# A change to a kernel

A Trainium2 kernel in Tile for eight cores. Each change is traced through the code before it is run; then its result is given, and at the end why.

## The inputs

From the reference program:

~~~python
D_MODEL = 1024
BATCH = 1
SEQ = 256
DEPTH = 1
DEC_BATCH = 1
DEC_SEQ = 256
PAST_LEN = 128
N_MOD = 6
D_SGU = D_MODEL
CHUNK = 128
SGU_HEADS = D_SGU // 128
SGU_HEAD_DIM = D_SGU // SGU_HEADS
D_POOL = D_MODEL
POOL_WINDOWS = (2, 4, 8, 16)
POOL_GROUPS = len(POOL_WINDOWS)
POOL_GROUP_DIM = D_POOL // POOL_GROUPS
N_BRANCH = 2
D_IN = 2 * D_SGU + D_POOL + N_BRANCH * D_MODEL
N_GROUPS = 4
EXPERTS_PER_GROUP = 8
N_EXPERTS = N_GROUPS * EXPERTS_PER_GROUP
TOP_K = 2
D_EXPERT = D_MODEL // 2
EXPERT_BLOCK = 128
ALPHA = (2.0 * DEPTH) ** 0.25
BETA = (8.0 * DEPTH) ** -0.25
LN_EPS = 1e-5
kernel_name = "hybrid_sgu_pool_hmoe_encoder"
_drawn_inputs = setup_float32
def setup_float32(seed: int = 0) -> dict:
    key = jax.random.key(0)
    ks = jax.random.split(key, 32)
    def nrm(k, shape, scale):
        return jax.random.normal(k, shape, jnp.float32) * scale
    L, D = DEPTH, D_MODEL
    return {
        "x_prompt": nrm(ks[0], (BATCH, SEQ, D), 1.0),
        "x_sample": nrm(ks[1], (DEC_BATCH, DEC_SEQ, D), 1.0),
        "c_prompt": nrm(ks[2], (BATCH, D), 1.0),
        "c_sample": nrm(ks[3], (DEC_BATCH, D), 1.0),
        "w_mod": nrm(ks[4], (L, D, N_MOD * D), 0.5 * D ** -0.5),
        "b_mod": nrm(ks[5], (L, N_MOD * D), 0.01),
        "w_in": nrm(ks[6], (L, D, D_IN), D ** -0.5),
        "b_in": nrm(ks[7], (L, D_IN), 0.01),
        "w_spatial": nrm(ks[8], (L, SGU_HEADS, CHUNK, CHUNK), CHUNK ** -0.5),
        "b_spatial": 1.0 + nrm(ks[9], (L, SGU_HEADS, CHUNK), 0.1),
        "sgu_g": 1.0 + nrm(ks[10], (L, D_SGU), 0.05),
        "sgu_b": nrm(ks[11], (L, D_SGU), 0.01),
        "w_pool": nrm(ks[12], (L, POOL_GROUPS, POOL_GROUP_DIM, POOL_GROUP_DIM), POOL_GROUP_DIM ** -0.5),
        "pool_scale": 1.0 + nrm(ks[13], (L, D_POOL), 0.05),
        "w_branch_a": nrm(ks[14], (L, D_SGU, D), D_SGU ** -0.5),
        "w_branch_b": nrm(ks[15], (L, D_POOL, D), D_POOL ** -0.5),
        "w_out": nrm(ks[16], (L, D, D), BETA * D ** -0.5),
        "ln1_g": 1.0 + nrm(ks[17], (L, D), 0.05),
        "ln1_b": nrm(ks[18], (L, D), 0.01),
        "w_router_group": nrm(ks[19], (L, D, N_GROUPS), D ** -0.5),
        "b_router_group": nrm(ks[20], (L, N_GROUPS), 0.01),
        "w_router_expert": nrm(ks[21], (L, D, N_EXPERTS), D ** -0.5),
        "b_router_expert": nrm(ks[22], (L, N_EXPERTS), 0.01),
        "w_exp_gate": nrm(ks[23], (L, N_EXPERTS, D, D_EXPERT), D ** -0.5),
        "w_exp_up": nrm(ks[24], (L, N_EXPERTS, D, D_EXPERT), D ** -0.5),
        "w_exp_down": nrm(ks[25], (L, N_EXPERTS, D_EXPERT, D), BETA * D_EXPERT ** -0.5),
        "ln2_g": 1.0 + nrm(ks[26], (L, D), 0.05),
        "ln2_b": nrm(ks[27], (L, D), 0.01),
    }
def setup_float32(seed=0):
    import zlib
    import numpy as np
    out = dict(_drawn_inputs(seed))
    spreads = {}
    factors = {'b_mod': 8.0,
     'b_in': 8.0,
     'b_spatial': 8.0,
     'sgu_g': 22.994,
     'sgu_b': 64.0,
     'pool_scale': 8.0,
     'ln1_b': 5.219,
     'b_router_group': 57.491,
     'b_router_expert': 51.264,
     'ln2_b': 6.241}
    for name, (base, spread) in spreads.items():
        noise = np.random.default_rng([zlib.crc32(name.encode()), seed]).standard_normal(out[name].shape)
        drawn = base * np.exp(spread * noise) if base else spread * noise
        out[name] = __import__('jax').numpy.asarray(drawn.astype(out[name].dtype))
    for name, factor in factors.items():
        out[name] = (out[name] * factor).astype(out[name].dtype)
    return out
def setup_inputs():
    return {k: jnp.asarray(v).astype(jnp.bfloat16) for k, v in setup_float32(0).items()}
~~~

## The kernel

This version passes the check below. Parts that the changes do not touch are left out, as marked.

~~~python
import numpy as np
import ml_dtypes
import concourse.bass as bass
from concourse import mybir
BF = mybir.dt.bfloat16
F32 = mybir.dt.float32
U32 = mybir.dt.uint32
I32 = mybir.dt.int32
ALU = mybir.AluOpType
ACT = mybir.ActivationFunctionType
AX = mybir.AxisListType
GROUPS = [list(range(8))]
ALL = ("core_a", "core_b", "hbm")
ALPHA = 2.0 ** 0.25
EPS = 1e-5
CAP = 128
SLOTS = 4 * CAP
NMIN = 32
LIM = CAP
def input_shard_spec():
    return {
        "x_prompt": (None, ALL, None),
# ... lines 23 to 32 left out
    }
def _consts():
    p = np.arange(128)
    ident = np.eye(128, dtype=np.float32)
    pair = 0.5 * (p[:, None] % 64 == p[None, :] % 64)
    tri = p[:, None] < p[None, :]
    onesh = np.ones((128, 128), np.float32)
    c1 = np.concatenate([ident, pair, tri, onesh], axis=1).astype(ml_dtypes.bfloat16)
    mt = np.zeros((4, 256, 256), np.float32)
    for gi, w in enumerate((2, 4, 8, 16)):
        for t in range(256):
            lo = max(t - w // 2, 0)
# ... lines 45 to 49 left out
def kernel(tc, ins, outs):
    nc = tc.nc
    PE, DVE, AC, POOL, SP = nc.tensor, nc.vector, nc.scalar, nc.gpsimd, nc.sync
# ... lines 53 to 55 left out
    mt_d = nc.inline_tensor(mt_np, "const_mt")
    import contextlib
    es = contextlib.ExitStack()
    with es:
        es.enter_context(tc.manual_schedule(engines={
            mybir.EngineType.PE, mybir.EngineType.DVE, mybir.EngineType.Activation, mybir.EngineType.Pool, mybir.EngineType.SP}))
        sb = es.enter_context(tc.tile_pool(name="sb", bufs=1))
        psp = es.enter_context(tc.tile_pool(name="ps", bufs=1, space=bass.MemoryType.PSUM))
        SHARE = dict(
            o2="P1", ow="R", x2="R2", y2="R2x", st2="R3",
            xs2="R2x", hT="R3", mT="P2",
            xrec="A", frec="A", dall="C", xg="C", fs="C", aall="D", oh="D", y="D",
            wmod="WM", h2all="WM", win="W2", orec="W2", wout="WO", wlast="WO",
            wpl="P1", h2T="P1", wpT="P2", stm="P2", tA="R", r1="R", r2="R", tB="R2", h2f="R2",
            wbb="R3", iota_s="R3", wba="R4", x1="R4", wpb="R5", wrow="R5", xn="S1", h2b="S1",
            dT="S3", mg="S3", zp="S4", aT="S4", xs="S2", o="S2",
        )
        def T(shape, dt=F32, name=None):
            return sb.tile(list(shape), dt, name=name, tag=SHARE.get(name, name))
        def PS(name, dt=F32, shape=None, tag="ps", bufs=8):
            return psp.tile(shape or ([128, 512] if dt == F32 else [128, 1024]), dt, name=name, tag=tag, bufs=bufs)
        F16 = mybir.dt.float16
        cT = T([128, 2], BF, "cT")
        xt = T([128, 512], BF, "xt")
        c1 = T([128, 512], BF, "c1")
        wmod = T([128, 6144], BF, "wmod")
        ones1 = T([1, 128], BF, "ones1")
        DVE.memset(ones1[:], 1.0)
        actw = T([1, 128], F32, "actw")
        zeros1 = T([1, 128], BF, "zeros1")
        DVE.memset(zeros1[:], 0.0)
        SP.dma_start(out=cT[:, 0:1], in_=ins["c_prompt"].rearrange("o p -> p o"))
        SP.dma_start(out=cT[:, 1:2], in_=ins["c_sample"].rearrange("o p -> p o"))
        for h in range(2):
            for s, nm in enumerate(("x_prompt", "x_sample")):
                (AC if h == 0 else POOL).dma_start(out=xt[h * 64 + s * 32 : h * 64 + s * 32 + 32, :], in_=ins[nm][0, :, h * 512 : (h + 1) * 512])
        AC.dma_start(out=c1[:], in_=c1_d[:, :])
        AC.activation(actw[:], ones1[:], ACT.Gelu_apprx_tanh)
        for i in range(2):
            SP.dma_start(out=wmod[:, 1024 * i : 1024 * i + 1024], in_=ins["w_mod"][0, :, 1024 * i : 1024 * i + 1024])
        win = T([128, 5, 8, 128], BF, "win")
        winv = ins["w_in"][0].rearrange("(k p) (m c) -> m p k c", p=128, m=5)
        def load_win(m, n=4):
            w = 8 // n
            return [SP.dma_start(out=win[:, m, w * i : w * i + w], in_=winv[m][:, w * i : w * i + w, bass.ds(pid * 128, 128)]) for i in range(n)]
        rows = T([64, 128], BF, "rows")
        SP.dma_start(out=rows[0:48, :], in_=ins["b_mod"][0].rearrange("(a b) -> a b", b=128))
        SP.dma_start(out=rows[48:53, :], in_=ins["b_in"][0].rearrange("(m c) -> m c", m=5)[:, bass.ds(pid * 128, 128)])
        SP.dma_start(out=rows[53:61, :], in_=ins["pool_scale"][0].rearrange("(a b) -> a b", b=128))
        rv = T([1, 384], BF, "rv")
        SP.dma_start(out=rv[:, 256:384], in_=ins["b_spatial"][0])
        SP.dma_start(out=rv[:, 0:128], in_=ins["b_in"][0:1, bass.ds(1024 + pid * 128, 128)])
        SP.dma_start(out=rv[:, 128:256], in_=ins["b_in"][0:1, bass.ds(2048 + pid * 128, 128)])
        wsp = T([128, 128], BF, "wsp")
        sgb = T([128, 2, 128], BF, "sgb")
        mt = T([128, 2, 256], BF, "mt")
        wpl = T([128, 4, 2, 256], BF, "wpl")
        wbb = T([128, 8, 128], BF, "wbb")
        wba = T([128, 8, 128], BF, "wba")
        wout = T([128, 8, 1024], BF, "wout")
        lnp = T([128, 4, 512], BF, "lnp")
        wrg = T([128, 2, 16], BF, "wrg")
        wre = T([128, 2, 128], BF, "wre")
        rbr = T([1, 36], BF, "rbr")
        wg, wu, wd = [], [], []
        for e in range(4):
            wg.append(T([128, 2, 4, 512], BF, f"wg{e}")[:])
            if e < 3:
                wu.append(T([128, 2, 4, 512], BF, f"wu{e}")[:])
                wd.append(T([128, 4, 1024], BF, f"wd{e}")[:])
        held = {}
        def later_loads_1():
            r = load_win(0) + load_win(3) + load_win(4)
            SP.dma_start(out=mt[:], in_=mt_d[bass.ds(pid // 2, 1)].rearrange("g p a t -> p (g a) t"))
            SP.dma_start(out=wsp[:], in_=ins["w_spatial"][0, 0])
            SP.dma_start(out=sgb[:, 0], in_=ins["sgu_g"][0:1, :].broadcast_to([128, 128]))
            SP.dma_start(out=sgb[:, 1], in_=ins["sgu_b"][0:1, :].broadcast_to([128, 128]))
            for i in range(8):
                SP.dma_start(out=wmod[:, 2048 + 512 * i : 2560 + 512 * i], in_=ins["w_mod"][0, :, 2048 + 512 * i : 2560 + 512 * i])
            for g in range(4):
                SP.dma_start(out=wpl[:, g], in_=ins["w_pool"][0, g].rearrange("(a p) c -> p a c", p=128))
            for w_, nm in ((wbb, "w_branch_b"), (wba, "w_branch_a")):
                for i in range(4):
                    SP.dma_start(out=w_[:, 2 * i : 2 * i + 2], in_=ins[nm][0].rearrange("(k p) c -> p k c", p=128)[:, 2 * i : 2 * i + 2])
            SP.dma_start(out=wrg[:], in_=ins["w_router_group"][0].rearrange("(h p j) c -> p h (j c)", p=128, j=4))
            SP.dma_start(out=wre[:], in_=ins["w_router_expert"][0].rearrange("(h p j) c -> p h (j c)", p=128, j=4))
            SP.dma_start(out=rbr[:, 0:4], in_=ins["b_router_group"][0:1, :])
            SP.dma_start(out=rbr[:, 4:36], in_=ins["b_router_expert"][0:1, :])
            for k in range(8):
                for c in range(2):
                    SP.dma_start(out=wout[:, k, c * 512 : c * 512 + 512], in_=ins["w_out"][0, k * 128 : (k + 1) * 128, c * 512 : c * 512 + 512])
            for i, nm in enumerate(("ln1_g", "ln1_b", "ln2_g", "ln2_b")):
                for h in range(2):
                    SP.dma_start(out=lnp[h * 64 : (h + 1) * 64, i], in_=ins[nm][0:1, h * 512 : (h + 1) * 512].broadcast_to([64, 512]))
            for e in range(4):
                held[e] = load_gu(wg[e], "w_exp_gate", e)
                if e < 3:
                    load_gu(wu[e], "w_exp_up", e)
                    load_dn(wd[e], e)
            return r
        def load_gu(t_, nm, e):
            v = ins[nm][0][bass.ds(pid + 8 * e, 1)].rearrange("e (h p j) f -> p (e h) (j f)", p=128, j=4)
            tv = t_.rearrange("p h j f -> p h (j f)")
            w = 512 if e == 0 else 1024
            return [SP.dma_start(out=tv[:, h, a : a + w], in_=v[:, h, a : a + w]) for h in range(2) for a in range(0, 2048, w)]
        def load_dn(t_, e):
            v = ins["w_exp_down"][0][bass.ds(pid + 8 * e, 1)].rearrange("e (p c) f -> p (e c f)", c=4)
            tv = t_.rearrange("p c f -> p (c f)")
            w = 512 if e == 0 else 1024
            for a in range(0, 4096, w):
                SP.dma_start(out=tv[:, a : a + w], in_=v[:, a : a + w])
        xrec = T([128, 2, 8, 8, 32], BF, "xrec")
        mod1_rec = T([128, 8, 32], F32, "mod1_rec")
        mod2_rec = T([128, 8, 64], F32, "mod2_rec")
        vrec = T([128, 8, 8], F32, "vrec")
        dall = T([128, 8, 512], BF, "dall")
        aall = T([128, 8, 512], BF, "aall")
        mrec = T([128, 8, 64], BF, "mrec")
        recs = [xrec, mod1_rec, mod2_rec, vrec, dall, aall, mrec]
        es1 = contextlib.ExitStack()
        cc = es1.enter_context(
            tc.collective(replica_groups=GROUPS, shared_outs=[t[:] for t in recs], sems=len(recs) + 1, stream="c1"))
        X_X, X_M1, X_M2, X_V, X_D, X_A, X_MG, X_X2 = range(8)
        def allgather(cc, i, dst, src):
            inc = cc.remote_dma_broadcast_einops(dst, src, remote_sem=cc.sems[i], repeat="R p f -> S p R f")
            cc.wait_inc(cc.sems[i], inc, acquire=[dst])
        def alltoall(cc, i, dst, src):
            inc = cc.remote_dma_broadcast_einops(dst, src, remote_sem=cc.sems[i], rearrange="R p S f -> S p R f")
            cc.wait_inc(cc.sems[i], inc, acquire=[dst])
        ident = c1[:, 0:128]
        tri = c1[:, 256:384]
# ... lines 187 to 195 left out
        sg = [T([128, 4, CAP], BF, f"sg{i}") for i in range(2)]
        up = [T([128, 4, CAP], BF, f"up{i}") for i in range(2)]
# ... lines 198 to 214 left out
        POOL.iota(iota_s[:], pattern=[[1, SLOTS]], base=0, channel_multiplier=0, allow_small_or_imprecise_dtypes=True)
        def warm(n):
            pz = PS("pz")
            for i in range(n):
                PE.matmul(pz[:], ident, c1[:], start=True, stop=True)
        nm_ = T([128, 1], F32, "nm_")
        def nmean2():
            return nm_[:]
        def pair_stats(src, nm, between=None, st=None):
            pm = PS(nm + "_pm")
            PE.matmul(pm[:, 0:2], ones1f[:], epsr[:], start=True, stop=False)
            if st is None:
                st = T([128, 6], F32, nm + "_st")
                DVE.bn_stats(out=st[:], in_=src)
            mv = T([128, 2], F32, nm + "_mv")
            DVE.bn_aggr(out=mv[:], in_=st[:])
            PE.matmul(pm[:, 0:2], pairf[:], mv[:], start=False, stop=True)
            if between is not None:
                between()
            mean = T([128, 2], F32, nm + "_mean")
            DVE.tensor_copy(out=mean[:], in_=pm[:, 0:2])
            dm = T([128, 1], F32, nm + "_dm")
            DVE.tensor_tensor(out=dm[:], in0=mv[:, 0:1], in1=mean[:, 0:1], op=ALU.subtract)
            var = T([128, 1], F32, nm + "_var")
            DVE.scalar_tensor_tensor(out=var[:], in0=dm[:], scalar=dm[:], in1=mean[:, 1:2], op0=ALU.mult, op1=ALU.add)
            rstd = T([128, 1], F32, nm + "_rstd")
            if between is not None:
                DVE.tensor_scalar(out=nm_[:], in0=mean[:, 0:1], scalar1=-1.0, scalar2=None, op0=ALU.mult)
            POOL.tensor_tensor(out=rstd[:], in0=var[:], in1=mhalf[:, 0:1], op=ALU.pow)
            return mean[:, 0:1], rstd[:]
        th = T([128, 2], F32, "th")
        AC.activation(th[:], cT[:], ACT.Tanh, scale=0.5)
        sc_f = T([128, 2], F32, "sc_f")
        silc = T([128, 2], BF, "silc")
        DVE.scalar_tensor_tensor(out=sc_f[:], in0=th[:], scalar=1.0, in1=cT[:], op0=ALU.add, op1=ALU.mult)
        DVE.tensor_scalar(out=silc[:], in0=sc_f[:], scalar1=0.5, scalar2=None, op0=ALU.mult)
        AC.copy(pairf[:], c1[:, 128:256])
        pm1 = PS("mod1_ps")
        for m in range(16):
            PE.matmul(pm1[:, 2 * m : 2 * m + 2], wmod[:, m * 128 : (m + 1) * 128], silc[:], start=True, stop=True)
        mean0, rstd0 = pair_stats(xt[:], "l0")
        part1 = T([128, 32], F32, "part1")
        AC.copy(part1[:], pm1[:, 0:32])
        allgather(cc, X_M1, mod1_rec[:], part1[:])
        xn = T([128, 512], BF, "xn")
        DVE.tensor_scalar(out=xn[:], in0=xt[:], scalar1=mean0, scalar2=rstd0, op0=ALU.subtract, op1=ALU.mult)
        pcol = PS("pcol", BF)
        PE.transpose(pcol[:, 0:61], rows[0:61, :], c1[0:61, 0:61])
        pxt = PS("pxt", BF)
        for j in range(4):
            PE.transpose(pxt[:, j * 128 : (j + 1) * 128], xn[:, j * 128 : (j + 1) * 128], ident)
        xnT = T([128, 2, 8, 32], BF, "xnT")
        DVE.tensor_copy(out=xnT[:].rearrange("p s c t -> p c s t"), in_=pxt[:, 0:512].rearrange("p (c s t) -> p c s t", c=8, s=2))
        col = T([128, 61], F32, "col")
        p1 = AC.copy(col[:], pcol[:, 0:61])
        for d in load_win(1, 2) + load_win(2, 2):
            tc.add_manual_dep(d.ins, p1.ins.name, mybir.DependencyInfo(mybir.DependencyClass.Sync, mybir.DependencyReason.DATA), reason="order")
        bcol = T([128, 2], F32, "bcol")
        AC.mul(bcol[:], col[:, 51:53], 0.5)
        mod1f = T([128, 16, 2], F32, "mod1f")
        DVE.tensor_reduce(out=mod1f[:].rearrange("p a b -> p (a b)"), in_=mod1_rec[:].rearrange("p r c -> p c r"), axis=AX.X, op=ALU.add)
        mod1 = T([128, 2, 2, 8], BF, "mod1")
        for i in range(2):
            for h in range(2):
                DVE.tensor_tensor(out=mod1[:, i].rearrange("p s (j h) -> p h j s", h=2)[:, h], in0=mod1f[:, i * 8 + 4 * h : i * 8 + 4 * h + 4],
                                  in1=col[:, i * 8 + 4 * h : i * 8 + 4 * h + 4].unsqueeze(2).broadcast_to([128, 4, 2]), op=ALU.add)
        xs = T([128, 2, 8, 32], BF, "xs")
        for s in range(2):
            scv = mod1[:, 1, s].unsqueeze(2).broadcast_to([128, 8, 32])
            shv = mod1[:, 0, s].unsqueeze(2).broadcast_to([128, 8, 32])
            DVE.scalar_tensor_tensor(out=xs[:, s], in0=scv, scalar=1.0, in1=xnT[:, s], op0=ALU.add, op1=ALU.mult)
            last = DVE.tensor_tensor(out=xs[:, s], in0=xs[:, s], in1=shv, op=ALU.add)
            allgather(cc, X_X if s == 0 else X_X2, xrec[:, s].rearrange("p r c t -> p r (c t)"), xs[:, s].rearrange("p c t -> p (c t)"))
        DVE.tensor_copy(out=identf[:], in_=ident)
        DVE.tensor_copy(out=ident16[:], in_=ident)
        for d in later_loads_1():
            tc.add_manual_dep(d.ins, last.ins.name, mybir.DependencyInfo(mybir.DependencyClass.Sync, mybir.DependencyReason.DATA), reason="order")
        warm(10)
        gv = T([128, 4, 128], BF, "gv")
        zp = T([128, 4, 128], BF, "zp")
        vst = T([128, 4, 6], F32, "vst")
        vmv = T([128, 4, 2], F32, "vmv")
        for t in range(4):
            ps = PS("pvp")
            for k in range(8):
                for c in range(4):
                    PE.matmul(ps[32 * c : 32 * c + 32, 0:256], xrec[:, t // 2, 4 * (t % 2) + c, 2 * (k % 4) + k // 4, :], win[:, 1:3, k, :], start=(k == 0), stop=False,
                              tile_position=(0, 32 * c))
            for c in range(4):
                PE.matmul(ps[32 * c : 32 * c + 32, 0:256], ones1[:, 0:32], rv[:, 0:256], start=False, stop=True, tile_position=(0, 32 * c))
# ... lines 305 to 310 left out
        gt = T([128, 2, 512], BF, "gt")
        def proj(m):
            ps = PS("pug")
            for s in range(2):
                for k in range(8):
                    PE.matmul(ps[:, s * 256 : (s + 1) * 256], win[:, m, k], xrec[:, s, :, 2 * (k % 4) + k // 4, :], start=(k == 0), stop=(k == 7))
            if m == 0:
                AC.activation(uT[:], ps[:], ACT.Gelu_apprx_tanh, bias=col[:, 48:49])
            else:
                AC.activation(gt[:, m - 3], ps[:], ACT.Tanh, bias=bcol[:, m - 3 : m - 2], scale=0.5)
# ... lines 321 to 326 left out
        DVE.tensor_copy(out=dT[:], in_=pd[:])
# ... lines 328 to 331 left out
        DVE.tensor_copy(out=wsT[:], in_=pws[:, 0:128])
# ... lines 333 to 341 left out
        DVE.tensor_reduce(out=mu[:], in_=vr[:, :, :, 0].rearrange("p r t -> p t r"), axis=AX.X, op=ALU.add)
        DVE.tensor_scalar(out=mu[:], in0=mu[:], scalar1=0.125, scalar2=None, op0=ALU.mult)
        dmu = T([128, 8, 4], F32, "dmu")
        DVE.tensor_tensor(out=dmu[:], in0=vr[:, :, :, 0], in1=mu[:].unsqueeze(1).broadcast_to([128, 8, 4]), op=ALU.subtract)
        DVE.tensor_tensor(out=dmu[:], in0=dmu[:], in1=dmu[:], op=ALU.mult)
        DVE.tensor_tensor(out=dmu[:], in0=dmu[:], in1=vr[:, :, :, 1], op=ALU.add)
        rs = T([128, 4], F32, "rs")
        DVE.tensor_reduce(out=rs[:], in_=dmu[:].rearrange("p r t -> p t r"), axis=AX.X, op=ALU.add)
        DVE.tensor_scalar(out=rs[:], in0=rs[:], scalar1=0.125, scalar2=EPS, op0=ALU.mult, op1=ALU.add)
# ... lines 351 to 355 left out
        DVE.tensor_tensor(out=vln[:], in0=vln[:], in1=sgb[:, 0].unsqueeze(1).broadcast_to([128, 4, 128]), op=ALU.mult)
        DVE.tensor_tensor(out=vln[:], in0=vln[:], in1=sgb[:, 1].unsqueeze(1).broadcast_to([128, 4, 128]), op=ALU.add)
# ... lines 358 to 362 left out
        DVE.tensor_tensor(out=aT[:], in0=pmx[:], in1=uT[:], op=ALU.mult)
# ... lines 364 to 386 left out
        DVE.scalar_tensor_tensor(out=tB[:], in0=gt[:, 1], scalar=1.0, in1=pB[:], op0=ALU.add, op1=ALU.mult)
        mod2f = T([128, 32, 2], F32, "mod2f")
        DVE.tensor_reduce(out=mod2f[:].rearrange("p a b -> p (a b)"), in_=mod2_rec[:].rearrange("p r c -> p c r"), axis=AX.X, op=ALU.add)
        DVE.tensor_tensor(out=mod2f[:], in0=mod2f[:], in1=col[:, 16:48].unsqueeze(2).broadcast_to([128, 32, 2]), op=ALU.add)
        mod2 = T([128, 32, 2], BF, "mod2")
        DVE.tensor_scalar(out=mod2[:, 0:8], in0=mod2f[:, 0:8], scalar1=0.5, scalar2=None, op0=ALU.mult)
        DVE.tensor_copy(out=mod2[:, 8:32], in_=mod2f[:, 8:32])
        DVE.tensor_scalar(out=mod2[:, 16:24], in0=mod2f[:, 16:24], scalar1=1.0, scalar2=None, op0=ALU.add)
        modb = T([128, 4, 512], BF, "modb")
        def bc_mod(i):
            pb = PS("pmb")
            for j in range(4):
                for c in range(4):
                    h, q = c // 2, c % 2
                    PE.matmul(pb[c * 32 : c * 32 + 32, j * 128 : (j + 1) * 128], mod2[:, i * 8 + h * 4 + j, q : q + 1].broadcast_to([128, 32]), ident,
                              start=True, stop=True, tile_position=(0, 32 * c))
            AC.copy(modb[:, i], pb[:])
        pA = PS("pA")
        for k in range(8):
            PE.matmul(pA[:], wba[:, k], aall[:, k], start=(k == 0), stop=(k == 7))
        tA = T([128, 512], BF, "tA")
        DVE.scalar_tensor_tensor(out=tA[:], in0=gt[:, 0], scalar=1.0, in1=pA[:], op0=ALU.add, op1=ALU.mult)
        mg = T([128, 8, 2, 32], BF, "mg")
        DVE.tensor_tensor(out=mg[:].rearrange("p r s t -> p s r t"), in0=tA[:].rearrange("p (s r t) -> p s r t", s=2, r=8),
                          in1=tB[:].rearrange("p (s r t) -> p s r t", s=2, r=8), op=ALU.add)
        alltoall(cc, X_MG, mrec[:], mg[:].rearrange("p r s t -> p r (s t)"))
        es1.close()
        for i in range(4):
            bc_mod(i)
        pt = PS("pt")
        for k in range(8):
            for h in range(2):
                PE.matmul(pt[h * 64 : (h + 1) * 64, :], mrec[:, k], wout[:, k, h * 512 : (h + 1) * 512], start=(k == 0), stop=(k == 7),
                          tile_position=(0, 64 * h))
        wlast = T([128, 2, 4096], BF, "wlast")
        wu.append(wlast[:, 0].rearrange("p (h j f) -> p h j f", h=2, j=4))
        wd.append(wlast[:, 1].rearrange("p (c f) -> p c f", c=4))
        load_gu(wu[3], "w_exp_up", 3)
        load_dn(wd[3], 3)
        h2all = T([128, 4, 1024], BF, "h2all")
        grec = T([128, 4, 32], F32, "grec")
        frec = T([128, 2, 8, 256], BF, "frec")
        orec = T([128, 2, 8, 256], BF, "orec")
        es2 = contextlib.ExitStack()
        cc = es2.enter_context(
            tc.collective(replica_groups=GROUPS, shared_outs=[t[:] for t in (h2all, grec, frec, orec)], sems=6, stream="c2"))
        wr = T([128, 8, 36], BF, "wr")
        AC.copy(wr[:, :, 0:4], wrg[:].rearrange("p h (j c) -> p (h j) c", j=4))
        AC.copy(wr[:, :, 4:36], wre[:].rearrange("p h (j c) -> p (h j) c", j=4))
        pmt = [PS("pmt", BF), PS("pmt", BF)]
        mT = T([128, 2, 4, 128], BF, "mT")
        pbc = PS("pbc")
        BC = T([128, 2, 36], F32, "BC")
        for i in range(2):
# ... lines 441 to 443 left out
            AC.copy(mT[:, i].rearrange("p j t -> p (j t)"), pmt[i][:, 0:512])
        def router_consts():
            for i in range(2):
                for d in range(2):
                    PE.matmul(pbc[d * 64 : (d + 1) * 64, i * 36 : (i + 1) * 36], (ones1 if i else zeros1)[:, 0:64], rbr[:], start=True, stop=False, tile_position=(0, 64 * d))
                for k in range(8):
                    for d in range(2):
                        PE.matmul(pbc[d * 64 : (d + 1) * 64, i * 36 : (i + 1) * 36], mT[:, i, k % 4, (k // 4) * 64 : (k // 4) * 64 + 64], wr[:, k], start=False, stop=(k == 7),
                                  tile_position=(0, 64 * d))
            AC.copy(BC[:].rearrange("p i c -> p (i c)"), pbc[:, 0:72])
            AC.activation(actw[:], ones1[:], ACT.Exp)
        r1 = T([128, 512], F32, "r1")
        DVE.tensor_tensor(out=r1[:], in0=pt[:], in1=modb[:, 0], op=ALU.mult)
        DVE.scalar_tensor_tensor(out=r1[:], in0=xt[:], scalar=ALPHA, in1=r1[:], op0=ALU.mult, op1=ALU.add)
# ... lines 458 to 460 left out
        DVE.scalar_tensor_tensor(out=x1[:], in0=r1[:], scalar=mean1, in1=lnp[:, 0], op0=ALU.subtract, op1=ALU.mult)
        DVE.scalar_tensor_tensor(out=x1[:], in0=x1[:], scalar=rstd1, in1=lnp[:, 1], op0=ALU.mult, op1=ALU.add)
# ... lines 463 to 465 left out
        DVE.scalar_tensor_tensor(out=h2f[:], in0=modb[:, 2], scalar=nmean2(), in1=xs2[:], op0=ALU.mult, op1=ALU.add)
# ... lines 467 to 485 left out
        DVE.scalar_tensor_tensor(out=h2b[:], in0=h2f[:], scalar=rstd2, in1=modb[:, 1], op0=ALU.mult, op1=ALU.add)
# ... lines 487 to 490 left out
        L = T([128, 36], F32, "L")
        DVE.scalar_tensor_tensor(out=L[:], in0=BC[:, 0], scalar=nmean2(), in1=pl[:, 0:36], op0=ALU.mult, op1=ALU.add)
        DVE.scalar_tensor_tensor(out=L[:], in0=L[:], scalar=rstd2, in1=BC[:, 1], op0=ALU.mult, op1=ALU.add)
        DVE.tensor_copy(out=lgp[:, 0:4], in_=L[:, 0:4])
        gm8 = T([128, 8], F32, "gm8")
        DVE.max(out=gm8[:], in_=lgp[:])
        gix = T([128, 8], U32, "gix")
        DVE.max_index(out=gix[:], in_max=gm8[:], in_values=lgp[:])
        gixf = T([128, 1], F32, "gixf")
        DVE.tensor_copy(out=gixf[:], in_=gix[:, 0:1])
        gmask = T([128, 4], F32, "gmask")
        DVE.tensor_scalar(out=gmask[:], in0=iota8[:, 0:4], scalar1=gixf[:], scalar2=None, op0=ALU.is_equal)
        ngm = T([128, 1], F32, "ngm")
        DVE.tensor_scalar(out=ngm[:], in0=gm8[:, 0:1], scalar1=-1.0, scalar2=None, op0=ALU.mult)
# ... lines 505 to 508 left out
        DVE.tensor_tensor(out=les[:], in0=L[:, 4:36].rearrange("p (g e) -> p g e", g=4), in1=gmask[:].unsqueeze(2).broadcast_to([128, 4, 8]), op=ALU.mult)
        lsel = T([128, 8], F32, "lsel")
        DVE.tensor_reduce(out=lsel[:], in_=les[:].rearrange("p g e -> p e g"), axis=AX.X, op=ALU.add)
        t8 = T([128, 8], F32, "t8")
        DVE.max(out=t8[:], in_=lsel[:])
        tix = T([128, 8], U32, "tix")
        DVE.max_index(out=tix[:], in_max=t8[:], in_values=lsel[:])
        tixf = T([128, 2], F32, "tixf")
        DVE.tensor_copy(out=tixf[:], in_=tix[:, 0:2])
        dlt = T([128, 1], F32, "dlt")
        DVE.tensor_tensor(out=dlt[:], in0=t8[:, 1:2], in1=t8[:, 0:1], op=ALU.subtract)
# ... lines 520 to 523 left out
        DVE.scalar_tensor_tensor(out=den[:], in0=e1[:], scalar=1.0, in1=gsum[:], op0=ALU.add, op1=ALU.mult)
        w01 = T([128, 2], F32, "w01")
        DVE.reciprocal(out=w01[:, 0:1], in_=den[:])
        DVE.tensor_tensor(out=w01[:, 1:2], in0=w01[:, 0:1], in1=e1[:], op=ALU.mult)
        g8a = T([128, 8], F32, "g8a")
        DVE.tensor_scalar(out=g8a[:], in0=iota8, scalar1=tixf[:, 0:1], scalar2=w01[:, 0:1], op0=ALU.is_equal, op1=ALU.mult)
        g8b = T([128, 8], F32, "g8b")
        DVE.tensor_scalar(out=g8b[:], in0=iota8, scalar1=tixf[:, 1:2], scalar2=w01[:, 1:2], op0=ALU.is_equal, op1=ALU.mult)
        DVE.tensor_tensor(out=g8a[:], in0=g8a[:], in1=g8b[:], op=ALU.add)
        G = T([128, 4, 8], F32, "G")
        gi = DVE.tensor_tensor(out=G[:], in0=gmask[:].unsqueeze(2).broadcast_to([128, 4, 8]), in1=g8a[:].unsqueeze(1).broadcast_to([128, 4, 8]), op=ALU.mult)
        for d in held[1][:1]:
            tc.add_manual_dep(d.ins, gi.ins.name, mybir.DependencyInfo(mybir.DependencyClass.Sync, mybir.DependencyReason.DATA), reason="order")
# ... lines 537 to 539 left out
        DVE.tensor_copy(out=mine[:], in_=grec[:].rearrange("p r (g e) -> p r g e", g=4)[:, :, :, bass.ds(pid, 1)].rearrange("p r g e -> p r (g e)"))
        msk = T([128, 4, 4], F32, "msk")
        DVE.tensor_scalar(out=msk[:], in0=mine[:], scalar1=0.0, scalar2=None, op0=ALU.is_gt)
        mskb = T([128, 4, 4], BF, "mskb")
        DVE.tensor_copy(out=mskb[:], in_=msk[:])
        wtok = T([128, 4], F32, "wtok")
        DVE.tensor_reduce(out=wtok[:], in_=mine[:], axis=AX.X, op=ALU.add)
# ... lines 547 to 554 left out
        DVE.tensor_scalar(out=cnti[:, 0:4], in0=pp[0:1, 16:20], scalar1=float(NMIN), scalar2=float(max(LIM, NMIN)), op0=ALU.max, op1=ALU.min)
        mk = T([128, 4, 4], F32, "mk")
        DVE.scalar_tensor_tensor(out=mk[:], in0=ppv, scalar=float(LIM), in1=msk[:], op0=ALU.is_lt, op1=ALU.mult)
        sl = T([128, 4, 4], F32, "sl")
        DVE.tensor_tensor(out=sl[:], in0=ppv, in1=iota_e[:].unsqueeze(1).broadcast_to([128, 4, 4]), op=ALU.add)
        DVE.tensor_tensor(out=sl[:], in0=sl[:], in1=mk[:], op=ALU.mult)
        slot = T([128, 4], F32, "slot")
        DVE.tensor_reduce(out=slot[:], in_=sl[:], axis=AX.X, op=ALU.add)
        DVE.tensor_scalar(out=slot[:], in0=slot[:], scalar1=-1.0, scalar2=None, op0=ALU.add)
        cnto = T([1, 8], I32, "cnto")
        cnt = T([1, 1], F32, "cnt")
        AC.copy(cnto[:, 0:4], pp[0:1, 16:20])
        ppS = T([128, 16], F32, "ppS")
        AC.copy(ppS[:], pp[:, 0:16])
        slot16 = T([128, 4], F16, "slot16")
        AC.copy(slot16[:], slot[:])
        whl = T([128, 2, 4], BF, "whl")
        AC.copy(whl[:, 0], wtok[:])
        oh = T([128, 4, SLOTS], BF, "oh")
        for c in range(4):
            DVE.tensor_scalar(out=oh[:, c], in0=iota_s[:], scalar1=slot[:, c : c + 1], scalar2=None, op0=ALU.is_equal)
        DVE.tensor_tensor(out=whl[:, 1], in0=wtok[:], in1=whl[:, 0], op=ALU.subtract)
        DVE.tensor_reduce(out=cnt[:], in_=pp[0:1, 16:20], axis=AX.X, op=ALU.max)
        DVE.tensor_copy(out=cnto[:, 4:5], in_=cnt[:])
        stm = T([128, 4, 512], BF, "stm")
        warm(4)
        why = "clamped to the range when they are written"
        srs = {}
        for eng, et in ((PE, mybir.EngineType.PE), (AC, mybir.EngineType.Activation)):
            _, nv = nc.values_load_multi_w_load_instructions(cnti[0:1, 0:4], engines=[et], min_val=NMIN, max_val=CAP, skip_runtime_bounds_check_because=why)
            srs[eng] = [eng.shape_register(e) for e in range(4)]
            eng.move_shape(srs[eng], [[(1, nv[e])] if eng is PE else [(1, nv[e]), (CAP, 4)] for e in range(4)])
        h2v = h2all[:].rearrange("p c (h m j) -> p c h j m", h=2, j=4)
        xg = T([128, 4, 8, CAP], BF, "xg")
        def gather(e):
            sr, sa = srs[PE][e], srs[AC][e]
            for h in range(2):
                pg = PS("pg")
                for j in range(4):
                    for c in range(4):
                        PE.matmul(pg[:, j * CAP : (j + 1) * CAP].shape_from_register(sr), h2v[:, c, h, j],
                                  oh[:, c, e * CAP : (e + 1) * CAP].shape_from_register(sr), start=(c == 0), stop=(c == 3))
                AC.activation(xg[:, e, 4 * h : 4 * h + 4].shape_from_register(sa), pg[:].rearrange("p (j c) -> p j c", j=4).shape_from_register(sa), ACT.Copy)
        stm = T([128, 4, 512], BF, "stm")
        def scatter_mat():
            psl = PS("psl")
            pwt = PS("pwt")
            pv, wv = (q_[:].rearrange("q (r c p) -> q c r p", c=4, p=16) for q_ in (psl, pwt))
            for c in range(4):
                PE.matmul(pv[:, c], slot16[:, c : c + 1].broadcast_to([128, 128]), ident16[:], start=True, stop=True)
            for c in range(4):
                for i in range(2):
                    PE.matmul(wv[:, c], whl[:, i, c : c + 1].broadcast_to([128, 128]), ident, start=(i == 0), stop=(i == 1))
            wrow = T([128, 512], F32, "wrow")
            AC.copy(wrow[:], pwt[:])
            for e in range(4):
                DVE.scalar_tensor_tensor(out=stm[:, e], in0=psl[:], scalar=iota_p[:, e : e + 1], in1=wrow[:], op0=ALU.is_equal, op1=ALU.mult)
        y = T([128, 4, 1024], BF, "y")
        hids = {}
        hid = [T([128, 4, CAP], BF, f"hid{i}") for i in range(2)]
        def gate_up(e):
            sr, sa = srs[PE][e], srs[AC][e]
            pgt, put = PS("pgt"), PS("put")
            for (p_, w_) in ((pgt, wg[e]), (put, wu[e])):
                wv = w_.rearrange("p h j (m c) -> p h j c m", c=4)
                for f in range(4):
                    for k in range(8):
                        PE.matmul(p_[:, f * CAP : (f + 1) * CAP].shape_from_register(sr), wv[:, k // 4, k % 4, f], xg[:, e, k].shape_from_register(sr),
                                  start=(k == 0), stop=(k == 7))
            pv, uv = (p_[:].rearrange("p (f c) -> p f c", f=4) for p_ in (pgt, put))
            AC.activation(sg[e % 2][:].shape_from_register(sa), pv.shape_from_register(sa), ACT.Silu)
            AC.activation(up[e % 2][:].shape_from_register(sa), uv.shape_from_register(sa), ACT.Copy)
            DVE.tensor_tensor(out=hid[e % 2][:], in0=sg[e % 2][:], in1=up[e % 2][:], op=ALU.mult)
            hids[e] = hid[e % 2]
        def down(e):
            for n in range(2):
                py = PS("py")
                for f in range(4):
                    PE.matmul(py[0:CAP, :], hids[e][:, f], wd[e][:, f, n * 512 : (n + 1) * 512], start=(f == 0), stop=(f == 3))
                if n == 0:
                    DVE.tensor_copy(out=y[:, e, 0:512], in_=py[0:CAP, :])
                else:
                    AC.copy(y[:, e, 512:1024], py[0:CAP, :])
        gather(0)
        gather(1)
        gate_up(0)
        gather(2)
        gather(3)
        gate_up(1)
        down(0)
        scatter_mat()
        gate_up(2)
        down(1)
        gate_up(3)
        down(2)
        fs = T([128, 8, 512], BF, "fs")
        pfs = {}
        def scatter(s, es_):
            if s not in pfs:
                pfs[s] = PS("pf")
            for e in es_:
                for h in range(2):
                    PE.matmul(pfs[s][h * 64 : (h + 1) * 64, :], stm[:, e, s * 64 : (s + 1) * 64], y[:, e, h * 512 : (h + 1) * 512], start=(e == 0), stop=(e == 3),
                              tile_position=(0, 64 * h))
            if es_[-1] == 3:
                if s % 2 == 0:
                    DVE.tensor_copy(out=fs[:, s], in_=pfs[s][:])
                else:
                    AC.copy(fs[:, s], pfs[s][:])
        for s in range(6):
            scatter(s, [0, 1, 2])
        down(3)
        for s in range(6):
            scatter(s, [3])
        for s in range(6, 8):
            scatter(s, [0, 1, 2, 3])
        novf = nc.values_load(cnto[0:1, 4:5], min_val=0, max_val=512)
        with tc.If(novf > LIM):
            for e in range(4):
                ne = nc.values_load(cnto[0:1, e : e + 1], min_val=0, max_val=512)
                with tc.If(ne > LIM):
                    boff = T([128, 1], F32, "boff")
                    DVE.memset(boff[:], float(LIM))
                    with tc.For_i(0, (ne + (CAP - 1 - LIM)) // CAP):
                        tg = T([128, 4], F32, "tg")
                        DVE.tensor_scalar(out=tg[:], in0=ppS[:].rearrange("p (r e) -> p r e", e=4)[:, :, e], scalar1=boff[:], scalar2=1.0, op0=ALU.subtract, op1=ALU.add)
                        DVE.tensor_tensor(out=tg[:], in0=tg[:], in1=msk[:, :, e], op=ALU.mult)
                        DVE.tensor_scalar(out=tg[:], in0=tg[:], scalar1=-1.0, scalar2=None, op0=ALU.add)
                        o2 = T([128, 4, CAP], BF, "o2")
                        ow = T([128, 4, CAP], BF, "ow")
                        for c in range(4):
                            DVE.tensor_scalar(out=o2[:, c], in0=iota_s[:, 0:CAP], scalar1=tg[:, c : c + 1], scalar2=None, op0=ALU.is_equal)
                        for c in range(4):
                            DVE.tensor_scalar(out=ow[:, c], in0=o2[:, c], scalar1=wtok[:, c : c + 1], scalar2=None, op0=ALU.mult)
                        x2 = T([128, 8, CAP], BF, "x2")
                        for h in range(2):
                            pq = PS("pq")
                            for j in range(4):
                                for c in range(4):
                                    PE.matmul(pq[:, j * CAP : (j + 1) * CAP], h2v[:, c, h, j], o2[:, c], start=(c == 0), stop=(c == 3))
                            AC.copy(x2[:, 4 * h : 4 * h + 4].rearrange("p j c -> p (j c)"), pq[:])
                        pq = [PS("pq"), PS("pq")]
                        for (p_, w_) in ((pq[0], wg[e]), (pq[1], wu[e])):
                            wv = w_.rearrange("p h j (m c) -> p h j c m", c=4)
                            for f in range(4):
# ... lines 700 to 714 left out
                        for s in range(8):
                            pf = PS("pf")
                            for h in range(2):
                                PE.matmul(pf[h * 64 : (h + 1) * 64, :], st2[:, s * 64 : (s + 1) * 64], y2[:, h * 512 : (h + 1) * 512], start=True, stop=True, tile_position=(0, 64 * h))
                            DVE.tensor_tensor(out=fs[:, s], in0=pf[:], in1=fs[:, s], op=ALU.add)
                        DVE.tensor_scalar(out=boff[:], in0=boff[:], scalar1=float(CAP), scalar2=None, op0=ALU.add)
        H2 = 256
        for q in range(2):
            alltoall(cc, 2 + q, frec[:, q].rearrange("p r f -> p r f"), fs[:, :, q * H2 : (q + 1) * H2])
        warm(4)
        r2 = T([128, 512], F32, "r2")
        st3 = T([128, 2, 6], F32, "st3")
        for q in range(2):
            cs = slice(q * H2, (q + 1) * H2)
            pF = PS("pF")
            for r in range(8):
                PE.matmul(pF[:, 0:H2], ident, frec[:, q, r], start=(r == 0), stop=(r == 7))
            DVE.tensor_tensor(out=r2[:, cs], in0=pF[:, 0:H2], in1=modb[:, 3, cs], op=ALU.mult)
            DVE.scalar_tensor_tensor(out=r2[:, cs], in0=x1[:, cs], scalar=ALPHA, in1=r2[:, cs], op0=ALU.mult, op1=ALU.add)
            DVE.bn_stats(out=st3[:, q], in_=r2[:, cs])
        mean3, rstd3 = pair_stats(None, "l3", st=st3)
        o = T([128, 2, H2], BF, "o")
        for q in range(2):
            cs = slice(q * H2, (q + 1) * H2)
            DVE.scalar_tensor_tensor(out=r2[:, cs], in0=r2[:, cs], scalar=mean3, in1=lnp[:, 2, cs], op0=ALU.subtract, op1=ALU.mult)
            DVE.scalar_tensor_tensor(out=o[:, q], in0=r2[:, cs], scalar=rstd3, in1=lnp[:, 3, cs], op0=ALU.mult, op1=ALU.add)
            allgather(cc, 4 + q, orec[:, q], o[:, q])
        for q in range(2):
            for s in range(2):
                for h in range(2):
                    eng = SP if h == 0 else AC
                    eng.dma_start(out=outs[s][0].rearrange("(r t) d -> t r d", t=32)[:, :, h * 512 + q * H2 : h * 512 + (q + 1) * H2],
                                  in_=orec[h * 64 + s * 32 : h * 64 + s * 32 + 32, q])
        es2.close()
~~~

## The check

Each version is built for the chip and then run in the instruction-level simulator with its race detector on. The run must end, and the outputs must be finite and agree with the reference within bounds. A version can fail by a data race, a semaphore race, a deadlock, NaN or inf, wrong values, a read of memory that it has not written, or a refusal by the build. The simulator fills memory that was never written with NaN and refuses most reads of bytes that still belong to an earlier tile. Tile gives a tile its slot at its first write; tiles of one tag take their slots in the order in which the code first writes them, while other ready work may be reordered; a deadlock over slots is found when the kernel is built.

## Change 1, to the kernel above

~~~diff
--- before.py
+++ after.py
@@ -62,9 +62,9 @@
         sb = es.enter_context(tc.tile_pool(name="sb", bufs=1))
         psp = es.enter_context(tc.tile_pool(name="ps", bufs=1, space=bass.MemoryType.PSUM))
         SHARE = dict(
-            o2="P1", ow="R", x2="R2", y2="R2x", st2="R3",
+            lnr="WM", o2="S1", ow="R", x2="R2", y2="R2x", st2="R3",
             xs2="R2x", hT="R3", mT="P2",
-            xrec="A", frec="A", dall="C", xg="C", fs="C", aall="D", oh="D", y="D",
+            xrec="A", frec="A", dall="C", xg="P1", fs="C", aall="D", oh="D", y="D",
             wmod="WM", h2all="WM", win="W2", orec="W2", wout="WO", wlast="WO",
             wpl="P1", h2T="P1", wpT="P2", stm="P2", tA="R", r1="R", r2="R", tB="R2", h2f="R2",
             wbb="R3", iota_s="R3", wba="R4", x1="R4", wpb="R5", wrow="R5", xn="S1", h2b="S1",
@@ -114,6 +114,7 @@
         wba = T([128, 8, 128], BF, "wba")
         wout = T([128, 8, 1024], BF, "wout")
         lnp = T([128, 4, 512], BF, "lnp")
+        lnr = T([1, 4, 1024], BF, "lnr")
         wrg = T([128, 2, 16], BF, "wrg")
         wre = T([128, 2, 128], BF, "wre")
         rbr = T([1, 36], BF, "rbr")
@@ -141,12 +142,11 @@
             SP.dma_start(out=wre[:], in_=ins["w_router_expert"][0].rearrange("(h p j) c -> p h (j c)", p=128, j=4))
             SP.dma_start(out=rbr[:, 0:4], in_=ins["b_router_group"][0:1, :])
             SP.dma_start(out=rbr[:, 4:36], in_=ins["b_router_expert"][0:1, :])
+            for i, nm in enumerate(("ln1_g", "ln1_b", "ln2_g", "ln2_b")):
+                SP.dma_start(out=lnr[:, i], in_=ins[nm][0:1, :])
             for k in range(8):
                 for c in range(2):
                     SP.dma_start(out=wout[:, k, c * 512 : c * 512 + 512], in_=ins["w_out"][0, k * 128 : (k + 1) * 128, c * 512 : c * 512 + 512])
-            for i, nm in enumerate(("ln1_g", "ln1_b", "ln2_g", "ln2_b")):
-                for h in range(2):
-                    SP.dma_start(out=lnp[h * 64 : (h + 1) * 64, i], in_=ins[nm][0:1, h * 512 : (h + 1) * 512].broadcast_to([64, 512]))
             for e in range(4):
                 held[e] = load_gu(wg[e], "w_exp_gate", e)
                 if e < 3:
@@ -252,10 +252,10 @@
         pm1 = PS("mod1_ps")
         for m in range(16):
             PE.matmul(pm1[:, 2 * m : 2 * m + 2], wmod[:, m * 128 : (m + 1) * 128], silc[:], start=True, stop=True)
-        mean0, rstd0 = pair_stats(xt[:], "l0")
         part1 = T([128, 32], F32, "part1")
         AC.copy(part1[:], pm1[:, 0:32])
         allgather(cc, X_M1, mod1_rec[:], part1[:])
+        mean0, rstd0 = pair_stats(xt[:], "l0")
         xn = T([128, 512], BF, "xn")
         DVE.tensor_scalar(out=xn[:], in0=xt[:], scalar1=mean0, scalar2=rstd0, op0=ALU.subtract, op1=ALU.mult)
         pcol = PS("pcol", BF)
@@ -264,7 +264,6 @@
         for j in range(4):
             PE.transpose(pxt[:, j * 128 : (j + 1) * 128], xn[:, j * 128 : (j + 1) * 128], ident)
         xnT = T([128, 2, 8, 32], BF, "xnT")
-        DVE.tensor_copy(out=xnT[:].rearrange("p s c t -> p c s t"), in_=pxt[:, 0:512].rearrange("p (c s t) -> p c s t", c=8, s=2))
         col = T([128, 61], F32, "col")
         p1 = AC.copy(col[:], pcol[:, 0:61])
         for d in load_win(1, 2) + load_win(2, 2):
@@ -273,6 +272,7 @@
         AC.mul(bcol[:], col[:, 51:53], 0.5)
         mod1f = T([128, 16, 2], F32, "mod1f")
         DVE.tensor_reduce(out=mod1f[:].rearrange("p a b -> p (a b)"), in_=mod1_rec[:].rearrange("p r c -> p c r"), axis=AX.X, op=ALU.add)
+        DVE.tensor_copy(out=xnT[:].rearrange("p s c t -> p c s t"), in_=pxt[:, 0:512].rearrange("p (c s t) -> p c s t", c=8, s=2))
         mod1 = T([128, 2, 2, 8], BF, "mod1")
         for i in range(2):
             for h in range(2):
@@ -413,6 +413,11 @@
         es1.close()
         for i in range(4):
             bc_mod(i)
+        for i in range(4):
+            pb = PS("plb")
+            for h in range(2):
+                PE.matmul(pb[h * 64 : (h + 1) * 64, :], ones1[:, 0:64], lnr[:, i, h * 512 : (h + 1) * 512], start=True, stop=True, tile_position=(0, 64 * h))
+            AC.copy(lnp[:, i], pb[:])
         pt = PS("pt")
         for k in range(8):
             for h in range(2):
@@ -585,7 +590,7 @@
             srs[eng] = [eng.shape_register(e) for e in range(4)]
             eng.move_shape(srs[eng], [[(1, nv[e])] if eng is PE else [(1, nv[e]), (CAP, 4)] for e in range(4)])
         h2v = h2all[:].rearrange("p c (h m j) -> p c h j m", h=2, j=4)
-        xg = T([128, 4, 8, CAP], BF, "xg")
+        xg = T([128, 2, 8, CAP], BF, "xg")
         def gather(e):
             sr, sa = srs[PE][e], srs[AC][e]
             for h in range(2):
@@ -594,7 +599,7 @@
                     for c in range(4):
                         PE.matmul(pg[:, j * CAP : (j + 1) * CAP].shape_from_register(sr), h2v[:, c, h, j],
                                   oh[:, c, e * CAP : (e + 1) * CAP].shape_from_register(sr), start=(c == 0), stop=(c == 3))
-                AC.activation(xg[:, e, 4 * h : 4 * h + 4].shape_from_register(sa), pg[:].rearrange("p (j c) -> p j c", j=4).shape_from_register(sa), ACT.Copy)
+                AC.activation(xg[:, e % 2, 4 * h : 4 * h + 4].shape_from_register(sa), pg[:].rearrange("p (j c) -> p j c", j=4).shape_from_register(sa), ACT.Copy)
         stm = T([128, 4, 512], BF, "stm")
         def scatter_mat():
             psl = PS("psl")
@@ -612,63 +617,67 @@
         y = T([128, 4, 1024], BF, "y")
         hids = {}
         hid = [T([128, 4, CAP], BF, f"hid{i}") for i in range(2)]
-        def gate_up(e):
-            sr, sa = srs[PE][e], srs[AC][e]
-            pgt, put = PS("pgt"), PS("put")
-            for (p_, w_) in ((pgt, wg[e]), (put, wu[e])):
-                wv = w_.rearrange("p h j (m c) -> p h j c m", c=4)
-                for f in range(4):
-                    for k in range(8):
-                        PE.matmul(p_[:, f * CAP : (f + 1) * CAP].shape_from_register(sr), wv[:, k // 4, k % 4, f], xg[:, e, k].shape_from_register(sr),
-                                  start=(k == 0), stop=(k == 7))
-            pv, uv = (p_[:].rearrange("p (f c) -> p f c", f=4) for p_ in (pgt, put))
-            AC.activation(sg[e % 2][:].shape_from_register(sa), pv.shape_from_register(sa), ACT.Silu)
-            AC.activation(up[e % 2][:].shape_from_register(sa), uv.shape_from_register(sa), ACT.Copy)
+        def gate(e):
+            proj_e(e, wg[e], sg[e % 2], ACT.Silu)
+        def upp(e):
+            proj_e(e, wu[e], up[e % 2], ACT.Copy)
             DVE.tensor_tensor(out=hid[e % 2][:], in0=sg[e % 2][:], in1=up[e % 2][:], op=ALU.mult)
             hids[e] = hid[e % 2]
+        def proj_e(e, w_, dst, fn):
+            sr, sa = srs[PE][e], srs[AC][e]
+            p_ = PS("pgt")
+            wv = w_.rearrange("p h j (m c) -> p h j c m", c=4)
+            for f in range(4):
+                for k in range(8):
+                    PE.matmul(p_[:, f * CAP : (f + 1) * CAP].shape_from_register(sr), wv[:, k // 4, k % 4, f], xg[:, e % 2, k].shape_from_register(sr),
+                              start=(k == 0), stop=(k == 7))
+            AC.activation(dst[:].shape_from_register(sa), p_[:].rearrange("p (f c) -> p f c", f=4).shape_from_register(sa), fn)
         def down(e):
-            for n in range(2):
-                py = PS("py")
-                for f in range(4):
-                    PE.matmul(py[0:CAP, :], hids[e][:, f], wd[e][:, f, n * 512 : (n + 1) * 512], start=(f == 0), stop=(f == 3))
-                if n == 0:
-                    DVE.tensor_copy(out=y[:, e, 0:512], in_=py[0:CAP, :])
+            py = [PS("py"), PS("py")]
+            for f in range(4):
+                for n in range(2):
+                    PE.matmul(py[n][0:CAP, :], hids[e][:, f], wd[e][:, f, n * 512 : (n + 1) * 512], start=(f == 0), stop=(f == 3))
+            DVE.tensor_copy(out=y[:, e, 0:512], in_=py[0][0:CAP, :])
+            AC.copy(y[:, e, 512:1024], py[1][0:CAP, :])
+        fs = T([128, 8, 512], BF, "fs")
+        def scatter(es_):
+            for s in range(8):
+                pf = PS("pf")
+                onto = es_[0] > 0
+                if onto and s % 2 == 1:
+                    PE.matmul(pf[:], ident, fs[:, s], start=True, stop=False)
+                for e in es_:
+                    for h in range(2):
+                        PE.matmul(pf[h * 64 : (h + 1) * 64, :], stm[:, e, s * 64 : (s + 1) * 64], y[:, e, h * 512 : (h + 1) * 512],
+                                  start=(e == es_[0] and not (onto and s % 2 == 1)), stop=(e == es_[-1]), tile_position=(0, 64 * h))
+                if s % 2 == 1:
+                    AC.copy(fs[:, s], pf[:])
+                elif onto:
+                    DVE.tensor_tensor(out=fs[:, s], in0=pf[:], in1=fs[:, s], op=ALU.add)
                 else:
-                    AC.copy(y[:, e, 512:1024], py[0:CAP, :])
+                    DVE.tensor_copy(out=fs[:, s], in_=pf[:])
         gather(0)
         gather(1)
-        gate_up(0)
+        gate(0)
+        upp(0)
         gather(2)
+        gate(1)
+        upp(1)
         gather(3)
-        gate_up(1)
         down(0)
         scatter_mat()
-        gate_up(2)
+        novf = nc.values_load(cnto[0:1, 4:5], min_val=0, max_val=512)
+        gate(2)
         down(1)
-        gate_up(3)
+        upp(2)
+        scatter([0, 1])
+        gate(3)
         down(2)
-        fs = T([128, 8, 512], BF, "fs")
-        pfs = {}
-        def scatter(s, es_):
-            if s not in pfs:
-                pfs[s] = PS("pf")
-            for e in es_:
-                for h in range(2):
-                    PE.matmul(pfs[s][h * 64 : (h + 1) * 64, :], stm[:, e, s * 64 : (s + 1) * 64], y[:, e, h * 512 : (h + 1) * 512], start=(e == 0), stop=(e == 3),
-                              tile_position=(0, 64 * h))
-            if es_[-1] == 3:
-                if s % 2 == 0:
-                    DVE.tensor_copy(out=fs[:, s], in_=pfs[s][:])
-                else:
-                    AC.copy(fs[:, s], pfs[s][:])
-        for s in range(6):
-            scatter(s, [0, 1, 2])
+        upp(3)
+        scatter([2])
         down(3)
-        for s in range(6):
-            scatter(s, [3])
-        for s in range(6, 8):
-            scatter(s, [0, 1, 2, 3])
-        novf = nc.values_load(cnto[0:1, 4:5], min_val=0, max_val=512)
+        scatter([3])
+        warm(4)
         with tc.If(novf > LIM):
             for e in range(4):
                 ne = nc.values_load(cnto[0:1, e : e + 1], min_val=0, max_val=512)
@@ -737,6 +746,8 @@
         for q in range(2):
             cs = slice(q * H2, (q + 1) * H2)
             DVE.scalar_tensor_tensor(out=r2[:, cs], in0=r2[:, cs], scalar=mean3, in1=lnp[:, 2, cs], op0=ALU.subtract, op1=ALU.mult)
+        for q in range(2):
+            cs = slice(q * H2, (q + 1) * H2)
             DVE.scalar_tensor_tensor(out=o[:, q], in0=r2[:, cs], scalar=rstd3, in1=lnp[:, 3, cs], op0=ALU.mult, op1=ALU.add)
             allgather(cc, 4 + q, orec[:, q], o[:, q])
         for q in range(2):
~~~

### Trace

1. The hunks, in order.
 - SHARE: `lnr` joins WM, `o2` moves from P1 to S1, `xg` moves from C to P1.
 - `lnr` [1,4,1024] bf16 is created; four DMAs on SP fill it before `wout`; the eight broadcast DMAs into `lnp` go.
 - `pair_stats(..., "l0")` moves behind the X_M1 allgather; the `xnT` copy moves behind the `mod1f` reduce.
 - Four `plb` banks are filled by K=1 matmuls and copied by AC into `lnp`.
 - `xg` becomes two-deep, indexed `e % 2`.
 - `gate_up` splits into `gate`/`upp`; `down` uses two `py` banks at once; `scatter` runs in three passes over `fs`.
 - `novf` loads earlier; `warm(4)` is added; the final loop is split in two.

2. Space. WM is sized by `wmod`, 6144·2 = 12288 B; `lnr` is 4·1024·2 = 8192 B. P1 holds `wpl` at 4·2·256·2 = 4096 B; the new `xg` is 2·8·128·2 = 4096 B. C keeps `dall` and `fs` at 8192 B. S1 holds `xn` at 1024 B; `o2` is 4·128·2 = 1024 B. No printed tag grows.

3. Does `lnr` in WM make a cycle? First writes are `wmod`, `lnr`, `h2all`. The SP write `SP.dma_start(out=lnr[:, i], ...)` must wait until every reader of `wmod` is done, and the readers of columns 2048..6143 come later in the code. SP then stalls with `wout` and the experts behind it. The question is whether those readers need anything behind `lnr` on SP. Their product returns through `mod2_rec`, which is read just after `tB`, so they precede that point; the exact lines are left out. What PE can need up to there is `win`, `mt`, `wsp`, `sgb`, the rest of `wmod`, `wpl` and `wbb`, and all of these are issued before `lnr`. `wout` first serves `pt`, afterwards. No cycle appears in the printed order.

4. `h2all` takes WM after `lnr`. The readers of `lnr` are the `plb` matmuls, written before the second collective opens, and they need only `lnr`, `ones1` and a free bank. So `h2all` can get its slot.

5. Are the `plb` operands legal and correct? `ones1[:, 0:64]` is [1,64], `lnr[:, i, h*512:...]` is [1,512], and the output is 64 partitions at column tile 64h: the same form as the `rbr` matmuls. Trip i=0,h=0 fills partitions 0..63 with columns 0..511 of `ln1_g`; h=1 fills 64..127 with 512..1023; i=3 does this for `ln2_b`. That is the layout the removed DMAs produced. A product of a bf16 value with 1.0 is exact. The Trainium skill's PSUM page says `first_mm` clears only the bank's written quadrants, so h=1 leaves h=0 alone. `AC.copy(lnp[:, i], pb[:])` writes every byte of `lnp` before the first printed read, in `x1`.

6. Moved statistics. `part1` depends only on `pm1`, so X_M1 is sent without `mean0`. Even if the engine that waits for X_M1 also runs a step of `pair_stats`, every core's send precedes its own wait and needs nothing from the statistics. `xnT` is still written before `xs` reads it; `pxt` merely holds its bank longer. No wait is turned round.

7. Does the two-deep `xg` lose data?
 - `gather(0)` fills half 0 and `gather(1)` half 1.
 - `gate(0)`, `upp(0)` read half 0; then `gather(2)` refills it.
 - `gate(1)`, `upp(1)` read half 1; then `gather(3)` refills it.
 - `gate(2)`, `upp(2)` read half 0; `gate(3)`, `upp(3)` read half 1.
 Every refill follows both reads of the older expert, and Tile orders the write after reads of the same tile. Each matmul reads the `nv[e]` columns that gather e wrote with the same count, so neither stale nor unwritten columns are touched.

8. P1 for `xg`: `h2T` is named for P1 in SHARE, and no printed line creates it; the logits `L` come from `pl` before any gather, since the gather needs `oh`, derived from `L`. The release of an `h2T` could therefore not depend on `xg`. D: `oh` is last read by `gather(3)`, and `y` is first written in `down(0)` after it, so that slot also turns over in order.

9. `sg`, `up`, `hid`. `gate(2)` rewrites `sg[0]` after the multiply of `upp(0)`. `upp(2)` rewrites `hid[0]` after `down(0)`; `upp(3)` rewrites `hid[1]` after `down(1)`. `down(2)` and `down(3)` follow their own `upp`, so `hids[e]` exists. The full-width multiply reads columns beyond `nv[e]` as the old version did; their initialisation sits in lines left out, and the buffers and index are unchanged.

10. `down`: `py[0]` and `py[1]` are two tiles, hence two banks, so interleaved groups cannot clear each other's bits. f=0 starts both and f=3 ends both.

11. `scatter`, first pass `[0, 1]`: `onto` is false; e=0 starts each half, e=1 stops it. `y` for 0 and 1 and `stm` were written by `down(0)`, `down(1)`, `scatter_mat()`. Pass `[2]`, s=0: start at e=2, then DVE adds PSUM to `fs`, one PSUM input only. s=1: `PE.matmul(pf[:], ident, fs[:, s], start=True, stop=False)` sets the bits on all four quadrants over 512 columns, and the two halves follow with start False and add. Pass `[3]`, s=7 is the same. All writes have K=128, one row tile, and matmuls complete in program order. AC then rewrites `fs[:, s]` after PE read it, a tracked dependency.

12. Rounding. `fs` is rounded to bf16 after each pass, three times instead of once. Each token has two experts, so the extra error is at bf16 level, as in the overflow path's additions to `fs`. This is not an evident breach.

13. PSUM slots. All tiles share eight banks. The banks of `plb`, `pgt`, `py` and `pf` are each drained by a copy, an activation or an add written directly after the group. Nothing now holds six `pf` banks across `down(3)`, so pressure falls.

14. `novf` reads `cnto[:, 4:5]`, written by `DVE.tensor_copy(out=cnto[:, 4:5], in_=cnt[:])` earlier in the code, so the earlier load still has its producer. It is held longer; nothing printed rewrites it.

15. `o2` in S1 follows `h2b`, apparently the source of the `h2all` send. Its use precedes the routed work, and Tile waits for the reader. The loop body never reads `h2b` in the printed lines. The last split only lets both first products precede the sends; both `o` halves are still written before their allgather.

16. Weighing. No fault was found. The riskiest access is the `lnr` DMA that holds SP until `wmod` is released; it closes because the inputs that can be needed up to that release are issued before `SP.dma_start(out=lnr[:, i], in_=ins[nm][0:1, :])`. Remaining doubt rests on the left-out `wmod` readers. The forecast is a pass.

Verdict before the run: it passes the check (chance of passing: 85 in 100).

### Result

The version passed the check.

## Why change 1 passed

A near version deadlocked:

~~~text
concourse.bass_interp.DeadlockException: Deadlock detected!
Tile fs_1206 (needed by I-1621, InstTensorCopy from kernel.py::658) is waiting for a slot of tag 'C' of pool 'sb' (bufs=1); all of that tag's slots are held by xg_1201.
Tile pgt_1664 (needed by I-1665, InstMatmult from kernel.py::632) is waiting for a slot of tag 'ps' of pool 'ps' (bufs=8); all of that tag's slots are held by pf_1616, pf_1622, pf_1628, pf_1634, pf_1640, pf_1646, pf_1652, pf_1658.
If the tiles on a line above must be live at the same time, raise bufs= for their tag or give some of them another tag.
[cut]
~~~

From that version to this one:

~~~diff
--- before.py
+++ after.py
@@ -63,7 +63,7 @@
         psp = es.enter_context(tc.tile_pool(name="ps", bufs=1, space=bass.MemoryType.PSUM))
         SHARE = dict(
-            lnr="WM", o2="P1", ow="R", x2="R2", y2="R2x", st2="R3",
+            lnr="WM", o2="S1", ow="R", x2="R2", y2="R2x", st2="R3",
             xs2="R2x", hT="R3", mT="P2",
-            xrec="A", frec="A", dall="C", xg="C", fs="C", aall="D", oh="D", y="D",
+            xrec="A", frec="A", dall="C", xg="P1", fs="C", aall="D", oh="D", y="D",
             wmod="WM", h2all="WM", win="W2", orec="W2", wout="WO", wlast="WO",
             wpl="P1", h2T="P1", wpT="P2", stm="P2", tA="R", r1="R", r2="R", tB="R2", h2f="R2",
@@ -591,5 +591,5 @@
             eng.move_shape(srs[eng], [[(1, nv[e])] if eng is PE else [(1, nv[e]), (CAP, 4)] for e in range(4)])
         h2v = h2all[:].rearrange("p c (h m j) -> p c h j m", h=2, j=4)
-        xg = T([128, 4, 8, CAP], BF, "xg")
+        xg = T([128, 2, 8, CAP], BF, "xg")
         def gather(e):
             sr, sa = srs[PE][e], srs[AC][e]
@@ -600,5 +600,5 @@
                         PE.matmul(pg[:, j * CAP : (j + 1) * CAP].shape_from_register(sr), h2v[:, c, h, j],
                                   oh[:, c, e * CAP : (e + 1) * CAP].shape_from_register(sr), start=(c == 0), stop=(c == 3))
-                AC.activation(xg[:, e, 4 * h : 4 * h + 4].shape_from_register(sa), pg[:].rearrange("p (j c) -> p j c", j=4).shape_from_register(sa), ACT.Copy)
+                AC.activation(xg[:, e % 2, 4 * h : 4 * h + 4].shape_from_register(sa), pg[:].rearrange("p (j c) -> p j c", j=4).shape_from_register(sa), ACT.Copy)
         stm = T([128, 4, 512], BF, "stm")
         def scatter_mat():
@@ -630,5 +630,5 @@
             for f in range(4):
                 for k in range(8):
-                    PE.matmul(p_[:, f * CAP : (f + 1) * CAP].shape_from_register(sr), wv[:, k // 4, k % 4, f], xg[:, e, k].shape_from_register(sr),
+                    PE.matmul(p_[:, f * CAP : (f + 1) * CAP].shape_from_register(sr), wv[:, k // 4, k % 4, f], xg[:, e % 2, k].shape_from_register(sr),
                               start=(k == 0), stop=(k == 7))
             AC.activation(dst[:].shape_from_register(sa), p_[:].rearrange("p (f c) -> p f c", f=4).shape_from_register(sa), fn)
@@ -662,7 +662,7 @@
         upp(0)
         gather(2)
-        gather(3)
         gate(1)
         upp(1)
+        gather(3)
         down(0)
         scatter_mat()
~~~

The likeliest place to break was tag C. `scatter([0, 1])` now makes the first write of `fs` before `gate(3)` and `upp(3)` run. If `xg` shared tag C and held four experts, `fs` would wait for the last reader of `xg`, expert 3's projections. Those projections stand behind the scatter in the code and need a PSUM bank.

The near version did this. Its message says `fs` waits for a slot of tag 'C' "held by xg_1201", and `pgt` waits for a bank while eight `pf` tiles hold all of `bufs=8`. Those are the eight `pf = PS("pf")` of one scatter pass: their copies into `fs` cannot start, so no bank is freed, so `xg` is never released.

Here `xg="P1"` takes `xg` off C, so `fs` follows only `dall`, and each `pf` can drain. P1 suffices because `xg = T([128, 2, 8, CAP], BF, "xg")` is 4096 B, the size of `wpl`. Two halves are safe because `gather(3)` now stands after `upp(1)`, the last reader of expert 1's data in half 1. `o2` moves from P1 to S1, behind `h2b`; nothing shown tells whether it had to.

The rule comes from the message: with bufs=1, a tag's next tile waits until the earlier one is released.

On a chip. No chip run of this version is shown, and a pass in the simulator leaves that open.

The trace in hindsight. The forecast was right, but the central risk was not traced. Step 2 only recorded "C keeps `dall` and `fs`", and step 13's "Nothing now holds six `pf` banks across `down(3)`" is true yet does not ask whether each `pf` can drain into `fs`: that rests on `xg` being off C. Step 7 supplied the other half, that each refill follows both readers.

Recounted: 12288, 8192, 4096 and 1024 B hold. Step 12 overstates the rounding: `gmask` puts both of a token's experts in one group, and a core holds one expert of each group (`pid + 8 * e`), so at most one expert on a core adds to a token. The other passes add zero to a value that is already bf16, and no extra error arises. 

Steps 3, 9 and 15 leaned on left-out lines (`wmod` readers, initialisation of `sg` and `up`, `h2b`). The pass settles for the simulator the doubts over `lnr` holding SP, the P1 and S1 turnover, and the rounding of step 12.

To carry over. When a change moves a tile's first write ahead of the last readers of a tile sharing its bufs=1 tag, check whether those readers need PSUM banks that the blocked copies would have freed.
